# A change to a kernel

A Trainium2 kernel in Tile. Each change is traced through the code before it is run; then its result is given, and at the end why.

## The inputs

From the reference program:

~~~python
D_MODEL = 1024
BATCH = 1
SEQ = 256
DEPTH = 2
GRID_W = 64
CTX_LEN = 256
N_MIXERS = 2
CHUNK = 64
EPS = 1e-6
N_ADA = 6
M_HEADS = 4
M_DV = D_MODEL // M_HEADS
M_DK = M_DV // 2
M_CONV = 3
M_QK = M_HEADS * M_DK
M_V = M_HEADS * M_DV
M_PROJ = 2 * M_QK + 2 * M_V + 4 * M_HEADS
H_HEADS = 8
H_DK = 128
H_DV = D_MODEL // H_HEADS
H_K = H_HEADS * H_DK
H_V = H_HEADS * H_DV
H_PROJ = 3 * H_K + 2 * H_V
N_EXPERTS = 16
N_GROUPS = 4
E_PER_GROUP = N_EXPERTS // N_GROUPS
TOP_K = 2
D_EXPERT = 512
N_MLSTM = (DEPTH + 1) // 2
N_HGRN = DEPTH // 2
kernel_name = 'hybrid_mlstm_hgrn2_moe_dit'
_drawn_inputs = setup_inputs
def setup_inputs(seed: int = 0) -> dict:
    key = jax.random.key(seed)
    ks = iter(jax.random.split(key, 32))
    f32 = jnp.float32
    def w(shape, fan_in, scale=1.0):
        return (scale * fan_in ** -0.5) * jax.random.normal(next(ks), shape, f32)
    def gain(shape):
        return 1.0 + 0.05 * jax.random.normal(next(ks), shape, f32)
    def small(shape, s=0.02):
        return s * jax.random.normal(next(ks), shape, f32)
    forget_base = jnp.linspace(3.0, 6.0, M_HEADS, dtype=f32)
    zeros_h = jnp.zeros((M_HEADS,), f32)
    gate_base = jnp.concatenate([zeros_h, forget_base, zeros_h, forget_base])
    return {
        'x': jax.random.normal(next(ks), (BATCH, SEQ, D_MODEL), f32),
        'c': jax.random.normal(next(ks), (BATCH, D_MODEL), f32),
        'ctx': jax.random.normal(next(ks), (BATCH, CTX_LEN, D_MODEL), f32),
        'c_ctx': jax.random.normal(next(ks), (D_MODEL,), f32),
        'ada_w': w((DEPTH, D_MODEL, N_ADA * D_MODEL), D_MODEL, 0.5),
        'ada_b': small((DEPTH, N_ADA * D_MODEL)),
        'norm_mix_g': gain((DEPTH, D_MODEL)),
        'norm_ffn_g': gain((DEPTH, D_MODEL)),
        'final_g': gain((D_MODEL,)),
        'm_w_in': w((N_MLSTM, D_MODEL, M_PROJ), D_MODEL),
        'm_conv_w': w((N_MLSTM, M_CONV, 2 * M_QK), M_CONV),
        'm_conv_b': small((N_MLSTM, 2 * M_QK)),
        'm_gate_b': gate_base + small((N_MLSTM, 4 * M_HEADS), 0.1),
        'm_head_g': gain((N_MLSTM, M_V)),
        'm_w_out': w((N_MLSTM, M_V, D_MODEL), M_V),
        'h_w_in': w((N_HGRN, D_MODEL, H_PROJ), D_MODEL),
        'h_lower_bounds': small((DEPTH, 2 * H_K), 0.1),
        'h_head_g': gain((N_HGRN, H_V)),
        'h_w_out': w((N_HGRN, H_V, D_MODEL), H_V),
        'router_w': w((D_MODEL, N_EXPERTS), D_MODEL),
        'router_bias': small((N_EXPERTS,), 0.01),
        'e_w_gate': w((DEPTH, N_EXPERTS, D_MODEL, D_EXPERT), D_MODEL),
        'e_w_up': w((DEPTH, N_EXPERTS, D_MODEL, D_EXPERT), D_MODEL),
        'e_w_down': w((DEPTH, N_EXPERTS, D_EXPERT, D_MODEL), D_EXPERT),
    }
def setup_inputs(seed=0):
    import zlib
    import numpy as np
    out = dict(_drawn_inputs(seed))
    spreads = {}
    factors = {'m_conv_b': 8.0, 'm_head_g': 3.044, 'h_lower_bounds': 8.0, 'h_head_g': 2.81}
    for name, (base, spread) in spreads.items():
        noise = np.random.default_rng([zlib.crc32(name.encode()), seed]).standard_normal(out[name].shape)
        drawn = base * np.exp(spread * noise) if base else spread * noise
        out[name] = __import__('jax').numpy.asarray(drawn.astype(out[name].dtype))
    for name, factor in factors.items():
        out[name] = (out[name] * factor).astype(out[name].dtype)
    return out
~~~

## The kernel

This version passes the check below. Parts that the changes do not touch are left out, as marked.

~~~python
import math
from contextlib import ExitStack
import concourse.bass as bass
import concourse.tile as tile
from concourse import mybir
from concourse.masks import make_identity
import concourse._compat as _compat
def _warn_once_fixed(msg, *args, **kwargs):
    kwargs.pop("level", None)
_compat.warn_once_per_call_stack = _warn_once_fixed
_compat.log.warn_once_per_call_stack = _warn_once_fixed
FT = mybir.dt.float32
FR = mybir.dt.float32r
I32 = mybir.dt.int32
U32 = mybir.dt.uint32
AF = mybir.ActivationFunctionType
OP = mybir.AluOpType
# ... lines 18 to 23 left out
NE = 16
# ... lines 25 to 29 left out
class Net:
    def __init__(self, tc, st):
# ... lines 32 to 36 left out
        self.wk = st.enter_context(tc.tile_pool(name="wk", bufs=2))
        self.ps = st.enter_context(tc.tile_pool(name="ps", bufs=2, space=PSUM))
        self.dr = st.enter_context(tc.tile_pool(name="dr", bufs=1, space=DRAM))
        self.wx = {}
        self.plan, self.loaded, self.free = [], 0, 0
        self.queue, self.limit, self.later = [], None, []
# ... lines 43 to 53 left out
        return self.ps.tile(list(shape), FT, name=tag, tag=tag, bufs={"mm": 4, "s": 2, "bc": 2}[tag])
# ... lines 55 to 79 left out
    def done(self, n=1):
        self.free += n
        self.pump()
# ... lines 83 to 94 left out
    def prep_unit(self, pool=False):
        key, fn, last = self.units.pop(0)
# ... lines 97 to 121 left out
        for _ in range(n):
# ... lines 123 to 168 left out
    def ada0_bias(self):
        nc = self.nc
        ab = self.ab0 = self.wk.tile([128, 512], FT, name="ab", tag="ab", bufs=2)
# ... lines 172 to 175 left out
    def ada0(self, norm):
        nc, ab = self.nc, self.ab0
# ... lines 178 to 198 left out
    def ada_bias(self, l, g):
        nc = self.nc
        ab = self.wk.tile([128, 512], FT, name="ab", tag="ab", bufs=2)
# ... lines 202 to 206 left out
    def ada(self, l, g, ahead=None):
        nc = self.nc
        ab = self.bias.pop(0)
# ... lines 210 to 257 left out
        return self.wk.tile([128, 256], mybir.dt.bfloat16, name="junk", tag="junk", bufs=1)[:, 0:n]
# ... lines 259 to 268 left out
    def normT(self, l, S, cols=False, dg=None):
# ... lines 270 to 286 left out
        def first(i, k2, f):
# ... lines 288 to 310 left out
        last = None
        for c, g in enumerate(todo):
# ... lines 313 to 316 left out
            last = new
            if early and g[0] == 1 or g is todo[-1]:
                second(*last)
                last = None
# ... lines 321 to 366 left out
    def gates(self, p):
# ... lines 368 to 371 left out
        F = F[0:36]
# ... lines 373 to 411 left out
    def m_proj(self, h, hT, out, ys=None):
        nc, mp = self.nc, self.mp
        if ys is None:
            ys = []
# ... lines 416 to 425 left out
        for _ in self.tok_proj(hT, range(4), ps):
# ... lines 427 to 431 left out
        nc.vector.tensor_scalar(ys[0], ys[0], 128.0 ** -0.5, None, op0=OP.mult)
        out[:] = [ys[0], ys[1], V]
# ... lines 434 to 443 left out
    def m_core(self, h, q, k, V, H):
        nc, mp = self.nc, self.mp
        nm, Wt, pos = [], [], ({}, {})
        for d in range(2):
            b = self.psum("bc", [128, 512])
# ... lines 449 to 454 left out
            Wt.append(mp.tile([128, 10, 128], FT, name=f"W{d}", tag=f"W{d}"))
        for s in range(4):
            if s % 2 == 0:
                yield
            S = self.psum("s", [128, 512])
            nc.tensor.matmul(S, k[:, s * 128:(s + 1) * 128], q, start=True, stop=True)
            for d in range(2):
                W = Wt[d]
# ... lines 463 to 466 left out
                for r0, r1 in self.runs([t for t in ts if t != s]):
                    nc.scalar.activation(W[:, at[r0]:at[r0] + r1 - r0],
                                         nm[d][0][:, r0 * 128:r1 * 128].rearrange("p (a b) -> p a b", b=128),
                                         AF.Exp, bias=a)
                nc.scalar.activation(W[:, at[s]], nm[d][1][:, s], AF.Exp, bias=a)
                for r0, r1 in self.runs(ts):
                    x = W[:, at[r0]:at[r0] + r1 - r0]
                    nc.vector.tensor_tensor(x, x, S[:, r0 * 128:r1 * 128].rearrange("p (a b) -> p a b", b=128),
                                            op=OP.mult)
        for t in range(4):
            if t % 2 == 0:
                yield
# ... lines 479 to 493 left out
    def gate(self, H, hT, js, heads, u):
# ... lines 495 to 498 left out
        for _ in self.tok_proj(hT, js, ps):
            yield
        r = self.rstd([H[:, i, u * 256 + b * n:u * 256 + (b + 1) * n] for i in range(len(js)) for b in range(m)], n)
        gs = []
        for p in ps:
            gs.append(self.wk.tile([128, 512], FT, name="og", tag="t2"))
            nc.scalar.activation(gs[-1], p, AF.Sigmoid)
        yield
# ... lines 507 to 512 left out
    def gates_silu(self, H, hT):
# ... lines 514 to 517 left out
        for u in range(4):
            ps = []
            for _ in self.tok_proj(hT, (2, 3), ps):
                yield
            if u == 0:
                r = self.rsqrt(sums(0, 6), 1.0 / 128, 12)
            g = self.wk.tile([128, 2, 2, 128], FT, name="og", tag="t2")
# ... lines 525 to 527 left out
            if u == 3:
                r = self.rsqrt(sums(6, 8), 1.0 / 128, 4)
                yield
# ... lines 531 to 534 left out
    def readout(self, H, nj, gcol, out, cols=False):
# ... lines 536 to 539 left out
        for k in range(KT):
            if k == KT // 2:
                yield
            p = self.psum("bc", [128, 512])
# ... lines 544 to 552 left out
    def out_proj(self, ro, yT, S, g, l, side):
# ... lines 554 to 559 left out
        for u in range(4):
            x = slice(u * 256, (u + 1) * 256)
            ps = []
            for i, _ in enumerate(self.tok_proj(yT, range(nj), ps)):
                if u == 0:
                    next(ro, None)
# ... lines 566 to 569 left out
            for j in range(nj):
                t = self.wk.tile([128, 512], FT, name="upd", tag="t3")[:, 0:256]
# ... lines 572 to 578 left out
    def router_T(self, S, u):
# ... lines 580 to 582 left out
        for k in range(2):
            p = self.psum("bc")
# ... lines 585 to 594 left out
    def hgrn_consts(self):
# ... lines 596 to 616 left out
        sx, tx = [self.wk.tile([128, 512], I32, name=n, tag="t2")[:, 0:128] for n in ("sx", "tx")]
# ... lines 618 to 621 left out
        for a in range(7):
            v.tensor_scalar(tx, sx, a, None, op0=OP.arith_shift_right)
            for j in range(2):
                v.tensor_scalar(self.lm[:, a, j], tx, 1, None, op0=OP.is_equal)
        self.one255 = self.ones[:, 0:1].to_broadcast([128, 255])
    def h_chunk(self, w_in, h):
        src = w_in.rearrange("(k p) n -> p k n", p=128)
        self.add(("h", h), [(slice(a * 128, (a + 1) * 128), src[:, :, a * D + h * 128:a * D + (h + 1) * 128])
                            for a in range(3)], (KT, 384))
    def h_proj(self, h, hT, out):
        nc, hq = self.nc, self.hq
        v = nc.vector
        X = hq.tile([128, 2, 512], FT, name="X", tag="X", bufs=2)
        T = hq.tile([128, 3, 256], FT, name="T", bufs=2)
        Kc = hq.tile([128, 2, 256], FT, name="Kc", bufs=1)
        q = hq.tile([128, 256], FT, name="q", bufs=2)
        out[:] = [X, T, Kc, q]
        for a in range(3):
# ... lines 640 to 642 left out
            for k in range(KT):
                self.mm3(p[:, n0:], [x[:, k] for x in u], [x[:, k, n0:] for x in hT], k == 0, k == KT - 1)
                if a and k == 3:
                    yield
            if a == 0:
                nc.scalar.activation(q, p[:, 256:], AF.Sigmoid)
                v.tensor_tensor(q, p[:, 256:], q, op=OP.mult)
                yield
                continue
            d = a - 1
            om, l1 = self.oml[:, d, h:h + 1], self.lbm1[:, d, h:h + 1]
            s = self.wk.tile([128, 512], FT, name="sgm", tag="t2")
            nc.scalar.activation(s, p, AF.Sigmoid, scale=-1.0)
            f = self.wk.tile([128, 512], FT, name="fc", tag="t3")
            nc.scalar.activation(f[:, 0:256], s[:, 0:256], AF.Identity, scale=l1, bias=1.0)
            nc.scalar.activation(T[:, d], s[:, 256:], AF.Identity, scale=l1, bias=1.0)
            nc.scalar.activation(X[:, d, 0:256], s[:, 256:], AF.Copy, scale=om)
            if d == 0:
                nc.gpsimd.tensor_copy(T[:, 2], T[:, 0])
            P = f[:, 256:512]
            if d == 0:
                v.memset(P[:, 255:256], 1.0)
                v.tensor_tensor_scan(P[:, 254::-1], f[:, 255:0:-1], self.one255, 1.0, op0=OP.mult, op1=OP.mult)
            else:
                v.memset(P[:, 0:1], 1.0)
                v.tensor_tensor_scan(P[:, 1:256], f[:, 0:255], self.one255, 1.0, op0=OP.mult, op1=OP.mult)
            v.scalar_tensor_tensor(Kc[:, d], s[:, 0:256], om, P, op0=OP.mult, op1=OP.mult)
            v.tensor_tensor(X[:, 1 - d, 256:], q, T[:, d], op=OP.mult)
            yield
    def h_core(self, h, pr, I, O):
        nc, hq = self.nc, self.hq
        v = nc.vector
        X, T, Kc, q = pr
        hs = slice(h * 128, (h + 1) * 128)
        A = hq.tile([128, 2, 256], FT, name="A", bufs=2)
        Ad = view(A, 0, [[384, 2], [1, 128]])
        kqs, tl = {}, [T]
        def prep(a):
            hh = 1 << a
            nb = 256 // hh
            T = tl[-1]
# ... lines 684 to 686 left out
            v.tensor_tensor(view(X, 0, [[512 + hh, 2], [2 * hh, nb], [1, hh]]),
                            view(X, 0, [[512 + hh, 2], [2 * hh, nb], [1, hh]]),
                            view(T, 1, [[nb - 1, 2], [2, nb], [0, hh]]), op=OP.mult)
            T2 = hq.tile([128, 3 * 128], FT, name="T2", bufs=2)
            v.tensor_tensor(T2[:, 0:3 * nb // 2], view(T, 0, [[2, 3 * nb // 2]]), view(T, 1, [[2, 3 * nb // 2]]),
                            op=OP.mult)
            tl.append(T2)
        def score(k_, q_):
            p = self.psum("s", [128, 2, 128])
            for j in range(2):
                t = slice(j * 128, (j + 1) * 128)
# ... lines 698 to 705 left out
        p = self.psum("bc")
# ... lines 707 to 715 left out
        yield
        p = self.psum("bc")
# ... lines 718 to 728 left out
        yield
# ... lines 730 to 733 left out
        yield
# ... lines 735 to 738 left out
        T = tl[-1]
        qs = hq.tile([128, 2, 256], FT, name="qs", bufs=1)
        v.tensor_scalar(qs[:, 0, 128:], X[:, 1, 384:512], T[:, 0:1], None, op0=OP.mult)
        v.tensor_scalar(qs[:, 1, 0:128], X[:, 0, 256:384], T[:, 3:4], None, op0=OP.mult)
        nc.scalar.activation(qs[:, 0, 0:128], X[:, 1, 256:384], AF.Copy)
        nc.scalar.activation(qs[:, 1, 128:], X[:, 0, 384:512], AF.Copy)
        yield
        p5, p6 = level(5), level(6)
        p = self.psum("bc", [128, 2, 128])
# ... lines 748 to 752 left out
        yield
        for j in range(2):
            p = self.psum("bc", [128, 2, 128])[:, 0]
            t = slice(j * 128, (j + 1) * 128)
# ... lines 757 to 762 left out
    def moe_consts(self, router_w, router_bias):
# ... lines 764 to 769 left out
        it = self.wk.tile([128, 512], I32, name="it", tag="t2")
# ... lines 771 to 804 left out
    def route(self, l, S, side, rows):
        nc, wk, mo, v = self.nc, self.h2p, self.mo, self.nc.vector
        J = len(S)
        T = self.T = J * 128
        pi = wk.tile([128, 2, J], I32, name="pi", bufs=1)
        pb = wk.tile([128, 2, J], FT, name="pb", bufs=1)
        nc.gpsimd.iota(pi, pattern=[[T, 2], [128, J]], base=-4096, channel_multiplier=1)
# ... lines 812 to 825 left out
        if not self.chip:
            self.H2 = self.dr.tile([T, D], FT, name=f"H2_{l}")
        hs = self.hs
        def modulated(j):
# ... lines 830 to 834 left out
            if not self.chip:
# ... lines 836 to 839 left out
        bc = lambda a: a[:, None, :].to_broadcast([128, J, NE])
        sel = wk.tile([128, J, NE], FT, name="sel", bufs=1)
        v.tensor_tensor(sel, s, bc(self.rb), op=OP.add)
# ... lines 843 to 894 left out
        qi = wk.tile([128, 2, J], I32, name="qi", bufs=1)
        qs = wk.tile([128, 2, J], I32, name="qs", bufs=1)
        with nc.allow_low_precision(reason="whole numbers below 2^13"):
            v.tensor_reduce(qi, x, axis=AX.X, op=OP.add)
        self.pos = mo.tile([128, 2, J], FT, name="pos", bufs=1)
        v.tensor_copy(self.pos, qi)
        x0 = self.pickM(0, 0, self.pickP(0, 0))
# ... lines 902 to 907 left out
        self.x0 = self.xpose(x0, 0)
# ... lines 909 to 914 left out
        for k, j in kj:
            v.tensor_scalar(A[:, k, j], self.iotaS, sf[:, k, j:j + 1], None, op0=OP.is_equal)
            v.tensor_scalar(B[:, k, j], self.iotaC, cf[:, k, j:j + 1], pb[:, k, j:j + 1], op0=OP.is_equal, op1=OP.mult)
        yield
        for k, j in kj:
            nc.tensor.matmul(p2[:, 0], A[:, k, j], B[:, k, j], start=(k, j) == kj[0], stop=(k, j) == kj[-1])
        ix = mo.tile([128, 2, NE * 8], I32, name="slotix", bufs=1)
        f0 = hp.tile([128, 128], FT, name="f0")
        f1 = hp.tile([128, 128], FT, name="f1")
        v.tensor_scalar(f0, p2[:, 0], float(T - 4096), -2.0 * T, op0=OP.is_ge, op1=OP.mult)
# ... lines 925 to 928 left out
        NB = T // 64
        fl = wk.tile([1, NB, NE], FT, name="flf", bufs=1)
        self.fl = mo.tile([1, NB, NE], I32, name="fl", bufs=1)
        self.lv = mo.tile([1, NE], I32, name="lv", bufs=1)
        self.anym = mo.tile([1, 1], I32, name="anym", bufs=1)
        v.tensor_tensor(fl, p[0:1, None, 64:64 + NE].to_broadcast([1, NB, NE]), self.blk[:, :NB], op=OP.is_gt)
        v.tensor_tensor(self.lv, fl[:, 1], fl[:, 2], op=OP.add)
        with nc.allow_low_precision(reason="zero or one"):
            v.tensor_reduce(self.anym, fl[:, self.NP], axis=AX.X, op=OP.max)
        v.tensor_copy(self.fl, fl)
        fh = wk.tile([1, NB, NE], FT, name="fhf", bufs=1)
        self.fh = mo.tile([1, NB, NE], I32, name="fh", bufs=1)
        v.tensor_scalar(fh, self.blk[:, :NB], 32.0, None, op0=OP.add)
        v.tensor_tensor(self.fh, p[0:1, None, 64:64 + NE].to_broadcast([1, NB, NE]), fh, op=OP.is_gt)
        self.late = mo.tile([1, 1], I32, name="late", bufs=1)
# ... lines 944 to 949 stand in the diff
            self.moves(self.gather, 0)
            for e in range(1, self.AHEAD):
                self.gather(e, 0)
            for e in range(1, self.MORE):
                self.moves(self.gather, e)
        for i in sorted(set(side)):
            for k, j in kj:
                if side[j] == i:
                    v.tensor_scalar(B[:, k, j], self.iotaC, cf[:, k, j:j + 1], w[:, k, j:j + 1], op0=OP.is_equal,
                                    op1=OP.mult)
        yield
        for i in sorted(set(side)):
            sj = [(k, j) for k, j in kj if side[j] == i]
            for k, j in sj:
                nc.tensor.matmul(p2[:, 1 + i], A[:, k, j], B[:, k, j], start=(k, j) == sj[0], stop=(k, j) == sj[-1])
            nc.scalar.activation(self.sw[:, i], p2[:, 1 + i], AF.Copy)
    NP, AHEAD, MORE = 3, 3, 2
    def moe_tiles(self, late=False):
        nc = self.nc
# ... lines 969 to 979 stand in the diff
        if self.chip:
            self.xg = [tiles("xa", 2), *[tiles("xb", 1)] * 2]
            self.tokens(self.mo.tile([128, self.T], I32, name="it2", bufs=1))
            return
        self.xg = [tiles("xa", self.AHEAD + 1), tiles("xb", self.MORE + 1), tiles("xc", self.MORE + 1)]
        for x in sum(self.xg, []):
            nc.gpsimd.memset(x, 0.0)
    def tokens(self, t):
        self.it2 = t
        self.nc.gpsimd.iota(t, pattern=[[2, self.T]], base=0, channel_multiplier=0)
    def xtile(self, e, b):
        return self.xg[b][e % len(self.xg[b])]
    def ytile(self, e, b):
        return self.yt[b][e % len(self.yt[b])]
    def gather(self, e, b, x=None):
        nc = self.nc
        a = e * 8 + b
        nc.gpsimd.indirect_dma_start(
            out=self.xtile(e, b) if x is None else x, out_offset=None,
            in_=self.H2.rearrange("t (h c) -> (t h) c", h=2),
            in_offset=bass.IndirectOffsetOnAxis(ap=self.ix[:, 0, a:a + 1], axis=0),
            bounds_check=2 * self.T - 1, oob_is_err=False)
    def scatter(self, e, b):
        c = e * 8 + b
        self.nc.gpsimd.memset(self.spacer, 0.0)
        i = self.nc.gpsimd.indirect_dma_start(
            out=self.F[self.l].rearrange("t (h c) -> (t h) c", h=2),
            out_offset=bass.IndirectOffsetOnAxis(ap=self.ix[:, 1, c:c + 1], axis=0),
            in_=self.ytile(e, b), in_offset=None,
            bounds_check=4 * self.T - 1, oob_is_err=False)
        for x in self.scat:
            self.tc.declare_no_dep(i.ins, x.ins, reason="rows of other tokens or choices")
        self.scat.append(i)
    def pickP(self, e, b):
        v, J = self.nc.vector, self.T // 128
        t = self.pos
# ... lines 1016 to 1022 stand in the diff
        v.tensor_tensor(P, P, E[:, J:], op=OP.add)
        return P
    def pickM(self, e, b, P):
        p = self.psum("s" if b else "bc")
        J = self.T // 128
        for j in range(J):
            for h in range(2):
                self.nc.tensor.matmul(p[64 * h:64 * h + 64], P[:, j], self.hs[j][:, h * 512:(h + 1) * 512], start=j == 0,
                                      stop=j == J - 1)
# ... lines 1032 to 1045 stand in the diff
        g = 32 if few else 64
        n = 8 * g
        for k in range(KT):
            if mid and k == KT // 2:
                next(mid)
            x = xT[:, k % 4, (k // 4) * 64:(k // 4) * 64 + g]
# ... lines 1052 to 1058 stand in the diff
    def downT(self, a, arm=0):
        nc = self.nc
        pt = self.psum("s" if arm else "bc")
        n = a.shape[1] // 128
        for f in range(n):
            nc.tensor.transpose(pt[:, f * 64:(f + 1) * 64], a[:, f * 128:(f + 1) * 128], self.ident[:64, :64])
        aT = (self.ml.tile([128, 256], FT, name=f"aT{arm}") if arm else
# ... lines 1066 to 1098 stand in the diff
        return self.tc.Switch({eng[x][0]: eng[x][1].value_load(f, min_val=0, max_val=n - 1) for x in engines}, n)
    def moves(self, move, e, engines="g"):
        for arm in self.arms(self.lv[:, e:e + 1], 3, engines):
            for b in range(1, 1 + arm):
                move(e, b)
# ... lines 1104 to 1125 stand in the diff
                after(j)
    def more(self, W, e, b):
        if b >= self.T // 64:
            return
        for arm in self.arms(self.fl[:, b, e:e + 1], 2, "gpav"):
            if arm == 1:
                if W is None:
                    W = []
                    for i, w in enumerate(self.ew):
                        n = w.shape[2]
                        t = self.slot(("x", "x", "z" if self.chip else "y")[i]).rearrange("p (k n) -> p k n", n=n)
                        self.nc.gpsimd.dma_start(t, w[e].rearrange("(k p) f -> p k f", p=128))
                        W.append(t)
                x, y = self.xg[2][0], self.yt[2][0]
                if self.chip:
                    x = self.pickM(2, 2, self.pickP(e, b))
                else:
                    self.gather(e, b, x)
                a = self.gate_up(W, self.xpose(x, 1), 1)
                self.weigh(self.downM(W, self.downT(a, 1), True), e, b, y)
                self.combine(e, b, y)
                self.more(W, e, b + 1)
    def blocks(self, W, e, b, t):
        if b + 1 == self.NP:
            self.finish(W, e, b, t)
            return
        for arm in self.arms(self.fl[:, b + 1, e:e + 1], 2, "pav"):
            if arm == 0:
# ... lines 1154 to 1208 stand in the diff
        for i in range(3 * NE):
            e, m = divmod(i, 3)
            w = (wg, wu, wd)[m][l, e]
            n = w.shape[1]
            self.add(("e", l, e, m), [(slice(0, n), r(w))], (4096 // n, n), ("ppppxxy", "ppppxxzz")[l][i % (7 + l)])
        if l in self.F:
            T = self.F[l].shape[0] // 2
            for c in range(T // 256):
                self.add(("F", l, c), [(slice((2 * j + k) * D, (2 * j + k + 1) * D),
                                        self.F[l][k * T + (2 * c + j) * 128:k * T + (2 * c + j + 1) * 128][:, None, :])
                                       for j in range(2) for k in range(2)], (1, 4096))
    def zero_rows(self, l):
        z = self.wk.tile([128, 512], FT, name="z", tag="t3")
        self.nc.gpsimd.memset(z, 0.0)
        o = self.F[l].rearrange("(p r) (h c) -> p (r h) c", p=128, c=512)
        self.nc.scalar.dma_start(o, z[:, None, :].to_broadcast(list(o.shape)))
    def moe_layer(self, l, S, side, pools, ew):
        nc = self.nc
        J = len(S)
        chip = self.chip = l not in self.F
        self.T = J * 128
        self.ew = [w[l] for w in ew]
        with ExitStack() as ph:
            self.mo = ph.enter_context(self.pool(f"mo{l}", 2))
            self.wx["x"] = ph.enter_context(self.pool(f"wx{l}", SLOTS["x"]))
            if chip:
                self.wx["z"] = ph.enter_context(self.pool(f"wz{l}", SLOTS["z"]))
            self.l, self.S = l, S
            with self.pool(f"h2{l}", 1, "right") as self.h2p:
                rows, self.g2 = {}, {}
                for i in sorted(set(side)):
                    rows[3, i] = self.row(l, i, 3, self.h2p.tile([128, D], FT, name=f"r3{i}"), nc.sync)
                    t = self.g2[i] = self.mo.tile([128, 512], FT, name=f"g2{i}", bufs=1)
                    for h in range(2):
                        nc.sync.dma_start(t[64 * h:64 * h + 64], self.MD[l][i, 5 * D + h * 512:5 * D + (h + 1) * 512]
# ... lines 1244 to 1249 stand in the diff
                next(route)
                experts = self.experts(l, route)
                next(experts)
            if not chip:
                pools.close()
            self.ml = ph.enter_context(self.pool(f"ml{l}", 1))
            if not chip:
                self.wx["y"] = ph.enter_context(self.pool(f"wy{l}", SLOTS["y"], "right"))
            self.moe_tiles(late=True)
            for _ in experts:
                pass
            self.done(3)
            fs = None
# ... lines 1263 to 1269 stand in the diff
                        self.moves(self.combine, NE - 1, "pv")
                    for arm in self.arms(self.anym, 2, "gpav"):
                        if arm == 1:
                            for e in range(NE):
                                self.more(None, e, self.NP)
            if chip:
                self.last()
            nc.scalar.preload_act_table(AF.Sqrt)
            self.warm(3)
            rs = []
            dg = None if chip else self.wk.tile([128, J, 128], FT, name="dg", tag="t3")
            def after(j):
                if j > 1 or j == 1 and chip:
                    i = 2 * len(rs)
                    r = self.rstd(S[i:i + 2], D, [self.xg[not chip][1].bitcast(mybir.dt.bfloat16)] * 2)
                    for k in range(0 if chip else 2):
                        nc.vector.tensor_scalar(dg[:, i + k], self.ident, r[:, k:k + 1], None, op0=OP.mult)
                    rs.append(r)
# ... lines 1288 to 1291 left out
            self.combine(NE - 1, 0, P=P, before=None if chip else before, after=after)
            if chip:
                self.last(rs[0])
                pools.close()
            else:
                self.done(J // 2)
            self.wx = {}
            return dg
def weave(main, others):
    for _ in main:
        for o in list(others):
            if next(o, others) is others:
                others.remove(o)
def body(tc, x, c, ctx, c_ctx, ada_w, ada_b, norm_mix_g, norm_ffn_g, final_g, m_w_in, m_conv_w, m_conv_b, m_gate_b,
# ... lines 1306 to 1308 left out
    with ExitStack() as st:
# ... lines 1310 to 1318 left out
        for h in range(5):
            for a in range(4):
                if h < 4 and a == (1, 2, 2, 2)[h]:
                    if h < 3:
                        n.m_chunk(m_w_in[0], h + 1)
                    else:
                        n.col_chunk(("mo", 0), m_w_in[0], 2048)
                n.ada_chunk(*ada[h], a, ada_w)
        n.col_chunk(("mo", 1), m_w_in[0], 2560)
# ... lines 1328 to 1340 left out
        S = [SS[j // 2][:, j % 2] for j in range(4)]
        rr = ExitStack()
        with ExitStack() as ph:
# ... lines 1344 to 1358 left out
            next(vl)
            n.limit = 1
# ... lines 1361 to 1364 left out
            n.limit = None
            n.pump()
            for _ in vl:
                pass
# ... lines 1369 to 1374 left out
            for h in range(2):
                n.add_units(("mo", h), n.tok_units(0) + n.tok_units(256))
# ... lines 1377 to 1380 left out
            next(nt)
# ... lines 1382 to 1388 left out
            for a in range(4):
                next(a0)
                if a == 1:
                    us += [n.unit() for _ in range(3)]
# ... lines 1393 to 1398 left out
                next(a0)
                if a == 0:
                    n.warm(1)
                next(nt)
                if a == 0:
                    n.warm(1)
                next(nt)
# ... lines 1406 to 1408 left out
            next(tail[0])
# ... lines 1410 to 1412 left out
            for _ in range(2):
                n.prep_unit(True)
            gt = n.gates(ps[0])
            next(gt)
            ys = [n.m_conv(0, a, ps[1 + a]) for a in range(2)]
            n.moe_consts(router_w, router_bias)
            cores = []
            for h in range(4):
# ... lines 1421 to 1423 left out
                weave(n.m_proj(h, hT, o, ys if h == 0 else None), tail + cores)
                if h == 0:
                    cores = [gt]
                for cr in tail + cores:
                    for _ in cr:
                        pass
# ... lines 1430 to 1433 left out
            for u in range(4):
                g = n.gate(H, hT, range(4), 4, u)
                for _ in range(2):
                    next(g)
                    for cr in tail + cores:
                        next(cr, None)
                if u == 1:
                    for cr in tail + cores:
                        for _ in cr:
                            pass
                if u == 3:
                    next(g)
# ... lines 1446 to 1448 left out
                    next(ro)
                for _ in g:
                    pass
# ... lines 1452 to 1463 left out
        n.limit = next(i for i, e in enumerate(n.plan) if e[0][0] == "F")
        dg = n.moe_layer(0, S, (0, 0, 1, 1), rr, (e_w_gate, e_w_up, e_w_down))
        rr = ExitStack()
        with ExitStack() as ph:
# ... lines 1468 to 1480 left out
            for i, _ in enumerate(n.normT(1, S, True, dg=dg)):
# ... lines 1482 to 1484 left out
            I = n.hp.tile([128, 4, D], FT, name="I", tag="H")
            H = SS[0]
            for u in range(4):
                ps = []
                for _ in n.tok_proj(hT, range(4), ps):
                    pass
# ... lines 1491 to 1501 left out
            for _ in range(9):
                next(gs)
                for cr in cores:
                    next(cr, None)
# ... lines 1506 to 1511 left out
            next(ro)
            for _ in gs:
                pass
# ... lines 1515 to 1526 left out
        def last(r=None):
            fg = [n.xg[k][0] for k in (0, 1)]
            if r is None:
# ... lines 1530 to 1532 left out
            for h in range(2):
                x = slice(h * 512, (h + 1) * 512)
# ... lines 1535 to 1539 left out
        n.last = last
# ... lines 1541 to 1544 left out
def kernel(**inputs):
    import numpy as _np
    import concourse.bacc as _bacc
    from concourse.bass_utils import run_bass_kernel_spmd as _run
# ... lines 1549 to 1559 left out
~~~

## The check

Each version is built for the chip and then run in the instruction-level simulator with its race detector on. The run must end, and the outputs must be finite and agree with the reference within bounds. A version can fail by a data race, a semaphore race, a deadlock, NaN or inf, wrong values, a read of memory that it has not written, or a refusal by the build. The simulator fills memory that was never written with NaN and refuses most reads of bytes that still belong to an earlier tile. Tile gives a tile its slot at its first write; tiles of one tag take their slots in the order in which the code first writes them, while other ready work may be reordered; a deadlock over slots is found when the kernel is built.

## Change 1, to the kernel above

~~~diff
--- before.py
+++ after.py
@@ -944,6 +944,13 @@
         v.tensor_tensor(self.late, self.fl[:, 1, NE - 1:], self.anym, op=OP.max)
         self.tk = mo.tile([128, NE * 8], FT, name="tk", bufs=1)
         v.tensor_scalar(self.tk, ix[:, 0], self.half, None, op0=OP.subtract)
+        if self.chip:
+            self.tkp = mo.tile([128, 2, NE // 2], FT, name="tkp", bufs=1)
+            first = self.tk.rearrange("p (i s b) -> p s i b", s=2, b=8)[:, :, :, 0]
+            for h in range(2):
+                for o in range(2):
+                    r = slice(64 * o, 64 * o + 64)
+                    nc.gpsimd.tensor_copy(self.tkp[r, h], first[r, h ^ o])
         self.sw = mo.tile([128, 2, 128], FT, name="sw", bufs=1)
         self.scat = []
         if not self.chip:
@@ -969,11 +976,12 @@
         if late:
             if self.chip:
                 v = [self.spare[:, i, h * 512:(h + 1) * 512] for i in range(2) for h in range(2)]
-                self.yt = [v[:2], v[2:3], v[3:]]
+                self.yp = v[:2], v[2:]
+                self.yt = [v] + [[self.ml.tile([128, 512], FT, name=f"y{i}")] for i in "bc"]
             else:
                 tiles = lambda name, n: [self.ml.tile([128, 512], FT, name=f"{name}{i}") for i in range(n)]
                 self.yt = [tiles("ya", 3), tiles("yb", 2), tiles("yc", 1)]
-            for x in sum(self.yt[1:], []):
+            for x in sum(self.yt, []):
                 nc.gpsimd.memset(x, 0.0)
             return
         tiles = lambda name, n: [self.mo.tile([128, 512], FT, name=f"{name}{i}", bufs=1) for i in range(n)]
@@ -1016,7 +1024,8 @@
         if e or b:
             t = self.wk.tile([128, 2, J], FT, name="pt")
             v.tensor_scalar(t, self.pos, -512.0 * e - 64.0 * b, None, op0=OP.add)
-        E = self.wk.tile([128, 512], FT, name="pe", tag="ab")[:, 0:J * 128].rearrange("p (k s) -> p k s", s=64)
+        E = self.wk.tile([128, 512], FT, name="pe", tag="t3" if b else "ab")[:, 0:J * 128].rearrange(
+            "p (k s) -> p k s", s=64)
         v.tensor_tensor(E, self.iotaS[:, None, 0:64].to_broadcast([128, 2 * J, 64]),
                         t.rearrange("p k j -> p (k j)")[:, :, None].to_broadcast([128, 2 * J, 64]), op=OP.is_equal)
         P = E[:, 0:J]
@@ -1032,14 +1041,17 @@
         x = self.xtile(e, b)
         self.nc.scalar.activation(x, p, AF.Copy)
         return x
-    def xpose(self, x, b):
+    def xpose(self, x, b, xT=None):
         nc = self.nc
         p = self.psum("s" if b else "bc")
         for q in range(4):
             nc.tensor.transpose(p[:, q * 128:(q + 1) * 128], x[:, q * 128:(q + 1) * 128], self.ident)
-        xT = (self.ml if b else self.mo).tile([128, 4, 128], FT, name=f"xT{b}", bufs=1 if b else 2)
+        if xT is None:
+            xT = self.xT(b)
         nc.scalar.activation(xT.rearrange("p a b -> p (a b)"), p, AF.Copy)
         return xT
+    def xT(self, b):
+        return (self.ml if b else self.mo).tile([128, 4, 128], FT, name=f"xT{b}", bufs=1 if b else 2)
     def gate_up(self, W, xT, arm=0, few=False, mid=None):
         nc = self.nc
         p = self.psum("s" if arm else "mm")
@@ -1052,7 +1064,8 @@
             for i in range(0, 128, g):
                 nc.tensor.matmul(p[i:i + g, 0:n], x, W[i // 64][:, k, i * 8 % 512:i * 8 % 512 + n],
                                  start=k == 0, stop=k == KT - 1)
-        a = (self.ml if arm else self.mo).tile([64, 512], FT, name=f"sg{arm}", bufs=1)[:, 0:n]
+        a = (self.ml.tile([64, 512], FT, name="sg") if arm else
+             self.wk.tile([128, 512], FT, name="sg", tag="ab")[0:64])[:, 0:n]
         nc.scalar.activation(a, p[0:64, 0:n], AF.Silu)
         nc.vector.tensor_tensor(a, a, p[64:128, 0:n], op=OP.mult)
         return a
@@ -1066,33 +1079,46 @@
               self.wk.tile([128, 512], FT, name="aT", tag="t2"))[:, 0:64 * n].rearrange("p (a b) -> p a b", a=n)
         nc.scalar.activation(aT, pt[:, 0:64 * n].rearrange("p (a b) -> p a b", a=n), AF.Copy)
         return aT
-    def downM(self, W, aT, arm=False):
+    def downM(self, W, aT, arm=False, swap=False, mid=None):
         p = self.psum("s" if arm else "mm")
         few = aT.shape[1] == 2
         g = 32 if few else 64
-        n = 8 * g
+        n, m = 8 * g, 128 // g
         for f in range(4):
+            if mid and f == 2:
+                mid()
             x = aT[:, f % 2, f // 2 * 32:f // 2 * 32 + 32] if few else aT[:, f]
-            for i in range(128 // g):
-                self.nc.tensor.matmul(p[g * i:g * i + g, 0:n], x, W[2][:, f, i * n:(i + 1) * n],
-                                      start=f == 0, stop=f == 3)
+            for i in range(m):
+                o = (i + swap * m // 2) % m * n
+                self.nc.tensor.matmul(p[g * i:g * i + g, 0:n], x, W[2][:, f, o:o + n], start=f == 0, stop=f == 3)
         return p
     def weigh(self, p, e, b, y=None, few=False):
         v = self.nc.vector
         c = e * 8 + b
-        y = self.ytile(e, b) if y is None else y
-        part = [(slice(64 * h, 64 * h + 32), slice(256 * q, 256 * q + 256), slice(64 * h + 32 * q, 64 * h + 32 * q + 32))
-                for h in range(2) for q in range(2)] if few else [(slice(0, 128), slice(0, 512), slice(0, 128))]
+        swap = self.swap(e, b)
+        if y is None:
+            ys = [self.yp[e // 2 % 2][h ^ swap] for h in range(2)] if self.chip and b == 0 else [self.ytile(e, b)] * 2
+        else:
+            ys = [y] * 2
+        if few:
+            part = [(slice(64 * h, 64 * h + 32), slice(256 * q, 256 * q + 256),
+                     slice(64 * h + 32 * q, 64 * h + 32 * q + 32)) for h in range(2) for q in range(2)]
+        else:
+            rs = (slice(0, 128),) if ys[0] is ys[1] else (slice(0, 64), slice(64, 128))
+            part = [(r, slice(0, 512), r) for r in rs]
         z = self.wk.tile([128, 512], FT, name="ze", tag="t3") if 0 in self.g2 else None
+        g = self.g2x if swap else self.g2[1]
         for r, x, o in part:
-            q = p[o, 0:x.stop - x.start]
-            v.scalar_tensor_tensor(y[r, x], q, self.sw[r, 1, c:c + 1], self.g2[1][r, x], op0=OP.mult, op1=OP.mult)
+            q, y = p[o, 0:x.stop - x.start], ys[r.start // 64]
+            v.scalar_tensor_tensor(y[r, x], q, self.sw[r, 1, c:c + 1], g[r, x], op0=OP.mult, op1=OP.mult)
             if 0 in self.g2:
                 v.scalar_tensor_tensor(z[r, x], q, self.sw[r, 0, c:c + 1], self.g2[0][r, x], op0=OP.mult, op1=OP.mult)
         if 0 in self.g2:
             for h in range(0, 128, 64) if few else (0,):
                 r = slice(h, h + 32) if few else slice(0, 128)
                 v.tensor_tensor(y[r], y[r], z[r], op=OP.add)
+    def swap(self, e, b):
+        return bool(self.chip and b == 0 and e % 2)
     def arms(self, f, n, engines):
         nc = self.nc
         eng = dict(g=(ET.Pool, nc.gpsimd), p=(ET.PE, nc.tensor), a=(ET.Activation, nc.scalar), v=(ET.DVE, nc.vector))
@@ -1104,22 +1130,33 @@
     def choice(self, e, b):
         c = e * 8 + b
         if self.chip:
-            P = self.mo.tile([128, self.T], FT, name="cl" if e == NE - 1 and b == 0 else "ch", bufs=1)
+            P = self.wk.tile([128, 512], FT, name="cb", tag="t3")[:, 0:self.T]
         else:
             P = self.xtile(e + 1, b)[:, 0:self.T] if b < self.NP else self.xg[1][2][:, 0:self.T]
         self.nc.vector.tensor_scalar(P, self.it2, self.tk[:, c:c + 1], None, op0=OP.is_equal)
         return P
+    def choices(self, i):
+        Ps = [self.ml.tile([128, self.T], FT, name=f"c{h}") for h in range(2)]
+        for h in range(2):
+            self.nc.vector.tensor_scalar(Ps[h], self.it2, self.tkp[:, h, i:i + 1], None, op0=OP.is_equal)
+        return Ps
     def combine(self, e, b, y=None, P=None, before=None, after=None):
         nc = self.nc
-        y = self.ytile(e, b) if y is None else y
-        P = self.choice(e, b) if P is None else P
+        two = type(P) is list
+        if not two:
+            y = self.ytile(e, b) if y is None else y
+            P = self.choice(e, b) if P is None else P
         for j, s in enumerate(self.S):
             if before:
                 before(j)
             for h in range(2):
                 p = self.psum("s" if b else "mm")
-                o = slice(64 * h, 64 * h + 64)
-                nc.tensor.matmul(p, P[o, j * 128:(j + 1) * 128], y[o], start=True, stop=True)
+                t = slice(j * 128, (j + 1) * 128)
+                if two:
+                    nc.tensor.matmul(p, P[h][:, t], self.yp[e // 2 % 2][h], start=True, stop=True)
+                else:
+                    o = slice(64 * h, 64 * h + 64)
+                    nc.tensor.matmul(p, P[o, t], y[o], start=True, stop=True)
                 x = s[:, h * 512:(h + 1) * 512]
                 nc.vector.tensor_tensor(x, x, p, op=OP.add)
             if after:
@@ -1154,55 +1191,72 @@
                 self.finish(W, e, b, t)
             else:
                 x = self.pickM(e, b + 1, self.pickP(e, b + 1)) if self.chip else self.xtile(e, b + 1)
-                x = self.xpose(x, b + 1)
+                xT = self.xT(b + 1)
+                self.finish(W, e, b, t, mid=lambda: self.xpose(x, b + 1, xT))
                 for many in self.arms(self.fh[:, b + 1, e:e + 1], 2, "pav"):
-                    a2 = self.gate_up(W, x, b + 1, not many)
-                    self.finish(W, e, b, t)
-                    t2 = self.downT(a2, b + 1)
+                    t2 = self.downT(self.gate_up(W, xT, b + 1, not many), b + 1)
                     if many:
                         self.blocks(W, e, b + 1, t2)
                     else:
                         self.finish(W, e, b + 1, t2, True)
-    def finish(self, W, e, b, t, few=False):
-        self.weigh(self.downM(W, t, b > 0), e, b, few=few)
+    def finish(self, W, e, b, t, few=False, mid=None):
+        self.weigh(self.downM(W, t, b > 0, self.swap(e, b), mid), e, b, few=few)
         if self.chip and b:
             self.combine(e, b)
+    def fetch(self, e):
+        if e + self.AHEAD < NE:
+            self.gather(e + self.AHEAD, 0)
+        if e + self.MORE < NE:
+            self.moves(self.gather, e + self.MORE)
     def experts(self, l, route):
         nc, chip = self.nc, self.chip
         nxt = self.x0
         for e in range(NE):
-            xT = nxt
+            xT, last = nxt, e == NE - 1
             W = [self.take(("e", l, e, i)) for i in range(3)]
+            P = C = None
             if chip:
-                P = self.pickP(e + 1, 0) if e + 1 < NE else None
-                C = self.choice(e - 1, 0) if e else None
-            a = self.gate_up(W, xT, mid=None if e else route)
+                if not last:
+                    P = self.pickP(e + 1, 0)
+                if e and e % 2 == 0:
+                    C = self.choices(e // 2 - 1)
+            else:
+                if e:
+                    self.fetch(e)
+                if last:
+                    self.limit = None
+                    self.tokens(self.xg[0][1].bitcast(I32)[:, 0:self.T])
+            nxt = None if last else self.xT(0)
+            def run(few):
+                a = self.gate_up(W, xT, few=few, mid=None if e else route)
+                if e == 0:
+                    next(route, None)
+                    yield
+                if not last:
+                    x = self.pickM(e + 1, 0, P) if chip else self.xtile(e + 1, 0)
+                if C:
+                    self.combine(e - 2, 0, P=C)
+                if not chip and not last:
+                    self.xpose(x, 0, nxt)
+                t = self.downT(a)
+                if chip and not last:
+                    self.xpose(x, 0, nxt)
+                if few:
+                    self.finish(W, e, 0, t, True)
+                else:
+                    self.blocks(W, e, 0, t)
             if e == 0:
-                next(route, None)
-                yield
-            if chip:
-                x = self.pickM(e + 1, 0, P) if e + 1 < NE else None
-                if e:
-                    self.combine(e - 1, 0, P=C)
-                t = self.downT(a)
-                nxt = self.xpose(x, 0) if e + 1 < NE else None
-                self.blocks(W, e, 0, t)
-                if e + 1 < NE:
-                    self.done(3)
-                continue
-            if e + self.AHEAD < NE:
-                self.gather(e + self.AHEAD, 0)
-            if e + self.MORE < NE:
-                self.moves(self.gather, e + self.MORE)
-            if e == NE - 1:
-                self.limit = None
-                self.tokens(self.xg[0][1].bitcast(I32)[:, 0:self.T])
-            if e + 1 < NE:
-                nxt = self.xpose(self.xtile(e + 1, 0), 0)
-            self.blocks(W, e, 0, self.downT(a))
-            if e + 1 < NE:
-                self.scatter(e, 0)
-                self.moves(self.scatter, e)
+                yield from run(False)
+                if not chip:
+                    self.fetch(e)
+            else:
+                for many in self.arms(self.fh[:, 0, e:e + 1], 2, "pav"):
+                    for _ in run(not many):
+                        pass
+            if not last:
+                if not chip:
+                    self.scatter(e, 0)
+                    self.moves(self.scatter, e)
                 self.done(3)
     def moe_chunks(self, l, wg, wu, wd):
         r = lambda w: w.rearrange("(k p) f -> p k f", p=128)
@@ -1244,6 +1298,10 @@
                                           .partition_broadcast(64))
                 if not chip:
                     self.limit = next(i for i, e in enumerate(self.plan) if e[0] == ("F", l, 0))
+                if chip:
+                    self.g2x = self.mo.tile([128, 512], FT, name="g2x", bufs=1)
+                    for h in range(2):
+                        nc.gpsimd.tensor_copy(self.g2x[64 * h:64 * h + 64], self.g2[1][64 - 64 * h:128 - 64 * h])
                 self.pump()
                 self.moe_tiles()
                 route = self.route(l, S, side, rows)
@@ -1263,7 +1321,7 @@
             if not chip:
                 fs = [self.take(("F", l, c))[:, 0].rearrange("p (j k d) -> p j k d", j=2, k=2) for c in range(J // 2)]
                 fs = [f[:, j] for f in fs for j in range(2)]
-            P = self.choice(NE - 1, 0)
+            P = self.choices(NE // 2 - 1) if chip else self.choice(NE - 1, 0)
             for arm in self.arms(self.anym if chip else self.late, 2, "gpav"):
                 if arm == 1:
                     if not chip:
~~~

### Trace

1. The hunks in order.
 - `route`, chip only: new `tkp` [128,2,8] in `mo`, four gpsimd copies from `tk`.
 - `moe_tiles`: chip `yp` is two pairs of spare views; `yt[1]`, `yt[2]` become new `ml` tiles `yb`, `yc`; all of `yt` is memset.
 - `pickP`: tag "t3" when b > 0.
 - `xpose`/`xT`: the destination may be passed in.
 - `gate_up`: arm 0 `sg` moves from `mo` to `wk` tag "ab".
 - `downM`: swapped column halves and a `mid` call.
 - `weigh`: per-half outputs, `g2x`.
 - `choice`, `choices`, `combine`: "t3" `cb`; `c0`, `c1` in `ml`; a paired 128-row matmul.
 - `blocks`, `finish`: transposition called inside `downM`.
 - `fetch`, `experts`: a Switch on `fh[:, 0, e]` around each expert from 1; gathers move.
 - `moe_layer`: `g2x` in `mo`; the last `choices(7)`.

2. `tkp` layout. `NE * 8` = 128 = i 8 × s 2 × b 8, so `first` is [128,2,8] and `first[r, h ^ o]` is [64,8], the shape of `tkp[r, h]`. For column i: `tkp[0:64, 0]` is expert 2i, `tkp[64:, 0]` is 2i+1; `tkp[0:64, 1]` is 2i+1, `tkp[64:, 1]` is 2i. Source and destination partitions agree, and both operands are SBUF, so GpSimd's lack of PSUM access does not matter. Written in `route` before its last yield; first read is at e=2.

3. Do the products land in the rows those choices name? Even e: `swap` is False, `downM` rows 0–63 hold columns 0–511 and rows 64–127 hold 512–1023. `ys` = [yp[0], yp[1]], so low rows of yp[0] get half 0 of expert 2i, high rows of yp[1] get half 1. Odd e: `o = (i + swap * m // 2) % m * n`, m=2: i=0 gives 512, i=1 gives 0. `ys` = [yp[1], yp[0]]: low rows of yp[1] get half 1, high rows of yp[0] half 0. Thus yp[h] holds half h of both experts, and `P[h]` selects exactly those experts. `g2x` low rows come from `g2[1][64:128]`, half 1, matching. The matrix closes.

4. The few case: g=32, n=256, m=4. With swap, i=0..3 reads 512, 768, 0, 256. `part` with h=0 takes rows 0–31 and 32–63 into columns 0–255 and 256–511 of `ys[0]`=yp[1]: half 1 in full. Rows 32–63 of y are not written. Could they be NaN? `for x in sum(self.yt, [])` clears all four views of `v`, which are the same views as `yp`, and also `ya`. Stale finite values from earlier experts meet selector zeros. For layer 0 the scatter bounds-checks such slots. Closed.

5. Is the few arm chosen rightly? `fh` is count > `blk`+32, and `run(not many)` makes arm 0 few. Row 0 exists because `fh` is [1,NB,NE]; reading blk[0] as 0 fits `fl[:, 1] + fl[:, 2]` counting extra blocks. Few drops `blocks`, right for at most 32 slots. `gate_up` few for arm 0 gives `a` [64,256]; `downT` gets n=2, `aT.shape[1] == 2`. The "t2" tile is sliced `0:64 * n`=128 columns and split by a=2. Agrees.

6. Pair lifetime. Weigh at e=0,1 writes yp pair 0, e=2,3 pair 1. `C = self.choices(e // 2 - 1)` at e=2 feeds `combine(0)`, reading pair 0; e=4 combines experts 2, 3 before its own weigh overwrites pair 0. At e=14 experts 12, 13 (pair 0) go. Afterwards `choices(7)` with `combine(NE-1)`: 15//2%2 = 1, pair 1, written at e=14,15. All eight pairs are added once. `more` and `blocks` with b>0 go through `choice`, not a list, with `y` in yb or yc.

7. PSUM. Does `mid` disturb an open group? `finish(..., mid=lambda: self.xpose(x, b + 1, xT))` runs after f=0,1. For b=0 downM is in "mm", the transposition in "s"; for b=1 both are "s", which has two bufs, each a [128,512] fp32 tile, one bank. pickM's "s" tile is freed when x is copied, needed before the transposition anyway. The Trainium skill (PSUM) says a clear covers only the written bank and quadrants, so the separate bank keeps downM's bits. In few mode the four outputs start at 0, 32, 64, 96, separate quadrants. Closed.

8. "ab" with two bufs: at chip e, `pickP(e + 1, 0)` holds one; `sg` in each arm takes the other. P is read by pickM in both arms, so it lives through the Switch. Would a nested pickP need a third? It now has `"t3" if b`, so no. At e=0 the route's E0 is read before `gate_up`; E1 and sg then take both slots across the yield. Nothing printed between that yield and the resume takes "ab". Any bias tile held there in layer 0 is not visible, but pickP there already took a slot. Note "t3": pe, then cb, sequential; layer 0 has ze only. No cycle.

9. `nxt = self.xT(0)` is made outside and first written in an arm. Tag xT0 has two bufs: xT(e) read by gate_up in both arms, and nxt; xT(e-1) ended with the prior Switch. Both arms write all of nxt before the next iteration reads it. Both paths execute `if not last` with the same writes. Could an arm skip it? Chip writes it after downT, layer 0 before; neither depends on `few`.

10. Layer 0 gathers. `fetch(e)` at e≥1 precedes gate_up: gather(e+3) writes xg[0][(e+3)%4], the slot of e-1, transposed during e-2. `moves` for e+2 writes slot (e-1)%3 of xb, last read in iteration e-1. e=0 fetches 3 and 2 after run. First trips 1, 2 were gathered by `route`. At e=15 `tokens` overwrites xg[0][1], the slot of 13, finished. Scatter follows the Switch, so ya is written first.

11. `choices` tiles: c0, c1 have one buf, made at e=2, read in both arms, reused at e=4; `ml` exists since resume follows its creation. Paired matmul: K=128, M=128, N=512, both operands from partition 0. Legal.

12. `g2x` copies 64 partitions to the opposite half on gpsimd, starts 0 and 64. The Trainium skill gives core k its own 16 partitions, and warns of Pool reading another core's preceding Pool output; here the input comes by DMA, and Tile supplies the wait. The skill does not refuse different input and output starts.

13. Space, chip: `ml` gains yb, yc 4096 and c0, c1 2048; `mo` loses sg0 2048, ch and cl 2048, gains g2x 2048 and tkp at most 128. Net about +4.2 KiB. SLOTS and several pools are left out, so the total cannot be formed.

14. Weighing: no fault found in values, ordering or slots. The riskiest new access is the paired read of `yp[e // 2 % 2][h]`, closed by the swap in `downM` matching `first[r, h ^ o]`, with the memset covering unused rows. Remaining doubt is the space in layer 1 and a tile first written in a Switch arm and read past it. The forecast is a pass.

Verdict before the run: it passes the check (chance of passing: 77 in 100).

### Result

The version passed the check.

## Why change 1 passed

A near version deadlocked:

~~~text
DeadlockException: Deadlock detected!
Tile pe_25906 (needed by I-25892, BassTileSwitchBlock from kernel.py::1188) is waiting for a slot of tag 'ab' of pool 'wk' (bufs=2); only 1 of that tag's slots is held (by pe_25720), but this control-flow block can't start until as many are free as its body uses.
If the tiles on a line above must be live at the same time, raise bufs= for their tag or give some of them another tag.
  line 1613, in kernel: with tile.TileContext(nc) as tc:
~~~

From that version to this one:

~~~diff
--- before.py
+++ after.py
@@ -1025,5 +1025,6 @@
             t = self.wk.tile([128, 2, J], FT, name="pt")
             v.tensor_scalar(t, self.pos, -512.0 * e - 64.0 * b, None, op0=OP.add)
-        E = self.wk.tile([128, 512], FT, name="pe", tag="ab")[:, 0:J * 128].rearrange("p (k s) -> p k s", s=64)
+        E = self.wk.tile([128, 512], FT, name="pe", tag="t3" if b else "ab")[:, 0:J * 128].rearrange(
+            "p (k s) -> p k s", s=64)
         v.tensor_tensor(E, self.iotaS[:, None, 0:64].to_broadcast([128, 2 * J, 64]),
                         t.rearrange("p k j -> p (k j)")[:, :, None].to_broadcast([128, 2 * J, 64]), op=OP.is_equal)
@@ -1130,5 +1131,5 @@
         c = e * 8 + b
         if self.chip:
-            P = self.ml.tile([128, self.T], FT, name="cb")
+            P = self.wk.tile([128, 512], FT, name="cb", tag="t3")[:, 0:self.T]
         else:
             P = self.xtile(e + 1, b)[:, 0:self.T] if b < self.NP else self.xg[1][2][:, 0:self.T]
~~~

The easiest place to break is tag "ab" of `wk`, two slots. With `self.chip`, from e=1, `P = self.pickP(e + 1, 0)` is written outside the new Switch on `self.fh[:, 0, e:e + 1]` and read in both arms, so one slot likely stays held until that Switch ends. Inside its arm where `few` is false, `blocks` opens the Switch on `self.fl[:, b + 1, e:e + 1]`. In the near version that body called `self.pickP(e, b + 1)` on "ab", for b + 1 = 1 and, through the recursion, 2.

The near run printed that `pe_25906` waited while "only 1 of that tag's slots is held (by pe_25720)". The deciding rule comes from that message: a control-flow block "can't start until as many are free as its body uses". One slot was free; the body likely counted two. The message does not say which call made each tile.

`tag="t3" if b else "ab"` sends every nested `pe` to "t3". The inner body then takes nothing from "ab": `sg` uses it only for arm 0.

In the earlier passing kernel the unconditional "ab" was protected because no per-expert Switch enclosed `blocks`: `pickM(e + 1, 0, P)` finished with `P` before `blocks`, and `sg` lay in `mo`.

The trace in hindsight. The forecast was right. Step 8 decided it: it saw that `P` lives through the Switch and that the nested `pickP` has "t3". It asked about a third live slot, though; as the message puts it, the nested block here "can't start until as many are free as its body uses". Step 14 named the paired `yp` read as riskiest instead.

False words: step 8, "layer 0 has ze only": `dg` in `moe_layer` also takes "t3" when not chip. Step 13, "about +4.2 KiB": its items give 6144 + 2048 + 128 − 4096 = 4224 bytes, about 4.1 KiB. Step 13 also left out that `sg1` and `sg2` in `ml` (`name=f"sg{arm}"`) become one `sg`, 2048 bytes less, so the net is at most 2176 bytes, about 2.1 KiB.

Steps 5 (`blk`), 7 (default PSUM shape), 8 (bias tiles) and 13 (pools) lean on left-out lines. The pass settles the space doubt and `nxt` being first written in an arm, for the build and simulator only.

To carry over. When code is wrapped in a Tile Switch, find each tag with tiles written outside and read inside, which stay held, and check that its remaining slots cover all that the body of each nested block that does not read those tiles uses before it can start.
